# A change to a kernel

A Trainium2 kernel in Tile. Each change is traced through the code before it is run; then its result is given, and at the end why.

## The inputs

From the reference program:

~~~python
D_MODEL = 1024
BATCH = 1
SEQ = 256
DEPTH = 2
D_MIX = D_MODEL
D_FF = 2816
NSA_HEADS = 8
NSA_KV_GROUPS = 2
NSA_HEAD_DIM = 64
NSA_GROUP_SIZE = NSA_HEADS // NSA_KV_GROUPS
NSA_OUT = NSA_HEADS * NSA_HEAD_DIM
NSA_KV_DIM = NSA_KV_GROUPS * NSA_HEAD_DIM
CMP_BLOCK = 32
CMP_STRIDE = 16
SLC_BLOCK = 64
SLC_TOPK = 8
WINDOW = 512
Q_BLOCK = 128
POOL_WINDOWS = (2, 4, 8, 16)
POOL_GROUPS = 4
POOL_GROUP_DIM = 64
POOL_DIM = POOL_GROUPS * POOL_GROUP_DIM
GLA_HEADS = 4
GLA_KEY_DIM = 32
GLA_VAL_DIM = 64
GLA_GATE_RANK = 16
GLA_TAU = 16.0
GLA_CHUNK = 64
GLA_QK = GLA_HEADS * GLA_KEY_DIM
GLA_OUT = GLA_HEADS * GLA_VAL_DIM
IN_SPLITS = (NSA_OUT, NSA_KV_DIM, NSA_KV_DIM, NSA_KV_DIM, NSA_KV_DIM, NSA_KV_DIM, NSA_KV_DIM,
             3 * NSA_HEADS, POOL_DIM, GLA_QK, GLA_QK, GLA_OUT, GLA_GATE_RANK, GLA_OUT)
D_IN = NSA_OUT + 6 * NSA_KV_DIM + 3 * NSA_HEADS + POOL_DIM + 2 * GLA_QK + 2 * GLA_OUT + GLA_GATE_RANK
ALPHA = (2.0 * DEPTH) ** 0.25
LN_EPS = 1e-5
def setup_inputs(seed=0):
    out = dict(first_inputs(seed))
    for name, value in second_inputs(seed + 1).items():
        if name != "x":
            out[name + "_2"] = value
    return out
def setup_inputs(seed=0):
    import zlib
    import numpy as np
    out = dict(_drawn_inputs(seed))
    spreads = {}
    factors = {'gla_ba': 4.08, 'gla_norm_g': 3.192}
    for name, (base, spread) in spreads.items():
        noise = np.random.default_rng([zlib.crc32(name.encode()), seed]).standard_normal(out[name].shape)
        drawn = base * np.exp(spread * noise) if base else spread * noise
        out[name] = __import__('jax').numpy.asarray(drawn.astype(out[name].dtype))
    for name, factor in factors.items():
        out[name] = (out[name] * factor).astype(out[name].dtype)
    return out
~~~

## The kernel

This version passes the check below. Parts that the changes do not touch are left out, as marked.

~~~python
import math
from contextlib import contextmanager
import numpy as np
import concourse.bass as bass
import concourse.tile as tile
from concourse import mybir
from concourse._compat import with_exitstack
F32 = mybir.dt.float32
F32R = mybir.dt.float32r
BF16 = mybir.dt.bfloat16
I32 = mybir.dt.int32
AF = mybir.ActivationFunctionType
ALU = mybir.AluOpType
AX = mybir.AxisListType
PSUM = bass.MemoryType.PSUM
P = 128
T = 256
NT = 2
D = 1024
KD = D // P
HB = 512
ALPHA = 4.0 ** 0.25
LN_EPS = 1e-5
UNIT = 2048
ALL3 = (slice(None),) * 3
POOL_WINDOWS = (2, 4, 8, 16)
NEG = -1e30
LEVELS = (2, 4, 8, 16, 32, 64, 128)
ROPE_THETA = np.float32(500000.0)
RMS_EPS = 1e-6
def host_consts():
    i = np.arange(P)
    tok = np.arange(T)
    parts = {"eye": np.eye(P)}
    parts["causal"] = np.where(i[None, :] <= i[:, None], 0.0, NEG)
    ends = 16 * np.arange(16) + 31
    cmpm = np.where((ends[None, :] <= tok[:, None]) & (np.arange(16)[None, :] < 15), 0.0, NEG)
    parts["cmpm"] = np.concatenate([np.tile(cmpm[t * P:(t + 1) * P], (1, 4)) for t in range(NT)], axis=1)
# ... lines 39 to 69 left out
    parts["last"] = np.tile(i[:, None] == P - 1, (1, P))
# ... lines 71 to 76 left out
    at, pos = 0, {}
    for k, v in parts.items():
        pos[k] = (at, v.shape[1])
        at += v.shape[1]
    return np.concatenate([v.astype(np.float32) for v in parts.values()], axis=1), pos
class Core:
    def __init__(self, ctx, tc, aps):
        self.tc, self.nc, self.a = tc, tc.nc, aps
        pool = lambda name, bufs, **k: ctx.enter_context(tc.tile_pool(name=name, bufs=bufs, **k))
        self.cp = pool("cp", 1)
        self.raw = pool("raw", 2)
        self.wp = pool("wp", 3)
        self.xp = pool("xp", 1)
        self.sp = pool("sp", 4)
        self.pm = pool("pm", 4, space=PSUM)
        nc = self.nc
        self.pos = aps["pos"]
        self.eye = self.const("eye")
        with self.phase("init", 2):
            self.init()
    def init(self):
        nc = self.nc
        self.eyeb = self.cp.tile([P, P], BF16, name="eyeb")
        nc.vector.tensor_copy(self.eyeb, self.eye)
        self.causal = self.cp.tile([P, P], BF16, name="causal")
        self.cmpm = self.cp.tile([P, 2 * 64], BF16, name="cmpm")
        self.glam = self.cp.tile([P, P], I32, name="glam")
# ... lines 104 to 107 left out
        self.chunkm = self.cp.tile([P, P], BF16, name="chunkm")
        nc.vector.tensor_copy(self.chunkm, self.const("chunkm", tmp=True))
        self.after = self.cp.tile([P, 2 * P], BF16, name="after")
        nc.vector.tensor_copy(self.after, self.const("after", tmp=True))
        self.sel = self.cp.tile([24, 8, P], BF16, name="sel")
# ... lines 113 to 115 left out
    def const_ap(self, name):
        at, n = self.pos[name]
        return self.a["consts"][:, at:at + n]
    def const(self, name, tmp=False):
        at, n = self.pos[name]
        t = self.t4([P, n], name) if tmp else self.cp.tile([P, n], F32, name="c_" + name)
        self.nc.sync.dma_start(t, self.a["consts"][:, at:at + n])
        return t
    @contextmanager
    def phase(self, name, t4=0, t2=0, t1=0, npy=4):
        with self.tc.tile_pool(name=name, bufs=1) as p, self.tc.tile_pool(name=name + "_ps", bufs=4, space=PSUM) as ps:
            old = getattr(self, "gp", None), getattr(self, "nt", None), getattr(self, "py", None), getattr(self, "npy", 4)
            self.gp, self.nt, self.py, self.npy = p, (t4, t2, t1), ps, npy
            yield p
            self.gp, self.nt, self.py, self.npy = old
    def t4(self, shape, name, dt=F32):
        return self.gp.tile(shape, dt, tag="t4", name=name, bufs=self.nt[0])
    def t2(self, shape, name, dt=F32):
        return self.gp.tile(shape, dt, tag="t2", name=name, bufs=self.nt[1])
    def t1(self, shape, name, dt=F32):
        return self.gp.tile(shape, dt, tag="t1", name=name, bufs=self.nt[2])
    def s(self, shape, name):
        return self.sp.tile(shape, F32, tag="s", name=name, bufs=36)
    def ps(self, name="pm"):
        return self.pm.tile([P, HB], F32, tag="pm", name=name)
    def psy(self, name="py", tag="py"):
        return self.py.tile([P, HB], F32, tag=tag, name=name, bufs=self.npy if tag == "py" else 4 - self.npy)
    def unit(self, parts, shape):
        nc = self.nc
        n = shape[0] * shape[1]
        raw = self.raw.tile([P, UNIT], F32, name="raw")
        hi = self.wp.tile([P, UNIT], F32R, name="whi")
        lo = self.wp.tile([P, UNIT], F32R, name="wlo")
        v = lambda t: t[:, :n].rearrange("p (a b) -> p a b", a=shape[0])
        for ix, src in parts:
            nc.sync.dma_start(v(raw)[ix], src)
        nc.scalar.activation(hi[:, :n], raw[:, :n], AF.Copy)
        nc.vector.tensor_tensor(lo[:, :n], raw[:, :n], hi[:, :n].bitcast(F32), op=ALU.subtract)
        return v(hi), v(lo)
    def kcols(self, w, c0, n):
        return w[:, c0:c0 + n].rearrange("(k p) c -> p k c", p=P)
    def kunit(self, w, c0, n):
        return self.unit([(ALL3, self.kcols(w, c0, n))], (KD, n))
    def runit(self, w, r0, nr):
        return self.unit([(ALL3, w[r0:r0 + nr * P, :].rearrange("(a p) c -> p a c", p=P))], (nr, D))
    def mm_b(self, out, w, x, c0, n=P):
        nc = self.nc
        (wh, wl), (xh, xl) = w, x
        for k in range(KD):
            for i, (a, b) in enumerate(((wh, xh), (wh, xl), (wl, xh))):
                nc.tensor.matmul(out, a[:, k, c0:c0 + n], b[:, k, :], start=(k == 0 and i == 0),
                                 stop=(k == KD - 1 and i == 2))
    def mm_a(self, out, x, t, w, c0, n):
        nc = self.nc
        (wh, wl), (xh, xl) = w, x
        ts = slice(t * P, (t + 1) * P)
        for k in range(KD):
            for i, (a, b) in enumerate(((xh, wh), (xh, wl), (xl, wh))):
                nc.tensor.matmul(out, a[:, k, ts], b[:, k, c0:c0 + n], start=(k == 0 and i == 0),
                                 stop=(k == KD - 1 and i == 2))
    def split(self, hi, lo, src):
        nc = self.nc
        nc.scalar.activation(hi, src, AF.Copy)
        nc.vector.tensor_tensor(lo, src, hi.bitcast(F32), op=ALU.subtract)
    def new_xT(self):
        return (self.xp.tile([P, KD, T], F32R, name="xTh"), self.xp.tile([P, KD, T], F32R, name="xTl"))
    def to_xT(self, xT, x, t):
        nc = self.nc
        for half in range(2):
            ps = self.psy()
            for j in range(4):
                k = 4 * half + j
                nc.tensor.transpose(ps[:, j * P:(j + 1) * P], x[:, k * P:(k + 1) * P], self.eye)
            s = slice(4 * half, 4 * half + 4)
            ts = slice(t * P, (t + 1) * P)
            self.split(xT[0][:, s, ts], xT[1][:, s, ts], ps.rearrange("p (k t) -> p k t", k=4))
    def rows(self, src, n, name):
        t = self.t4([P, n], name)
        self.nc.sync.dma_start(t, bass.AP(tensor=src.tensor, offset=src.offset, ap=[[0, P], [1, n]]))
        return t
    def rstd(self, var, eps, n=1, scale=1.0):
        nc = self.nc
        t = lambda name: self.s([P, n], name)
        v, y, h, e = t("rv"), t("ry"), t("rh"), t("re")
        nc.vector.tensor_scalar(v, var, scale, eps, op0=ALU.mult, op1=ALU.add)
        nc.vector.tensor_scalar(y.bitcast(I32), v.bitcast(I32), -0.5, float(0x5F3759DF), op0=ALU.mult, op1=ALU.add)
        nc.vector.tensor_scalar(h, v, -0.5, None, op0=ALU.mult)
        for _ in range(3):
            if n == 1:
                nc.vector.scalar_tensor_tensor(e, y, y, h, op0=ALU.mult, op1=ALU.mult)
            else:
                nc.vector.tensor_tensor(e, y, y, op=ALU.mult)
                nc.vector.tensor_tensor(e, e, h, op=ALU.mult)
            nc.vector.scalar_tensor_tensor(y, e, 1.5, y, op0=ALU.add, op1=ALU.mult)
        return y
    def rows_of(self, cols):
        nc = self.nc
        b = self.sp.tile([P, 3, 8], BF16, tag="s", name="parts", bufs=36)
        d = self.s([P, 8], "rest")
        nc.vector.tensor_copy(b[:, 0], cols)
        nc.vector.tensor_tensor(d, cols, b[:, 0], op=ALU.subtract)
        nc.vector.tensor_copy(b[:, 1], d)
        nc.vector.tensor_tensor(d, d, b[:, 1], op=ALU.subtract)
        nc.vector.tensor_copy(b[:, 2], d)
        ps = self.py.tile([24, P], BF16, tag="py", name="pr", bufs=self.npy)
        nc.tensor.transpose(ps, b.rearrange("p a q -> p (a q)"), self.eyeb)
        r = self.sp.tile([24, P], BF16, name="rows", bufs=4)
        nc.vector.tensor_copy(r, ps)
        return r
    def ln(self, x, ys, coef, g, b, xT):
        nc = self.nc
        for t in range(NT):
            v = self.t4([P, D], "lnv")
            st = self.s([P, 2, 6], "st")
            ax = self.t4([P, D], "ax")
            nc.gpsimd.tensor_scalar(ax, x[:, t], ALPHA, None, op0=ALU.mult)
            for h in range(2):
                s = slice(h * HB, (h + 1) * HB)
                nc.vector.scalar_tensor_tensor(v[:, s], ys[t][h], coef, ax[:, s], op0=ALU.mult, op1=ALU.add)
                nc.vector.bn_stats(st[:, h], v[:, s])
            mv = self.s([P, 2], "mv")
            nc.vector.bn_aggr(mv, st)
            r = self.rstd(mv[:, 1:2], LN_EPS)
            nc.vector.tensor_scalar(v, v, mv[:, 0:1], r, op0=ALU.subtract, op1=ALU.mult)
            nc.vector.tensor_tensor(v, v, g, op=ALU.mult)
            nc.vector.tensor_tensor(x[:, t], v, b, op=ALU.add)
            self.to_xT(xT, x[:, t], t)
    def down(self, ys, h, w, first, last):
        nc = self.nc
        (hh, hl), (wh, wl) = h, w
        nj = wh.shape[1]
        for j in range(nj):
            for t in range(NT):
                ts = slice(t * P, (t + 1) * P)
                for i, (a, b) in enumerate(((hh, wh), (hh, wl), (hl, wh))):
                    for q in range(2):
                        nc.tensor.matmul(ys[t][q], a[:, j, ts], b[:, j, q * HB:(q + 1) * HB],
                                         start=(first and j == 0 and i == 0), stop=(last and j == nj - 1 and i == 2))
    def new_ys(self):
        return [[self.ps("ys") for _ in range(2)] for _ in range(NT)]
    def swiglu(self, xT, wg, wu, wd, F):
        nc = self.nc
        nch = F // 256
        ys = self.new_ys()
        pend = None
        for c in range(nch):
            g = self.kunit(wg, c * 256, 256)
            u = self.kunit(wu, c * 256, 256)
            pg = self.psy()
            pu = self.psy()
            for j in range(2):
                self.mm_b(pg[:, j * T:(j + 1) * T], g, xT, j * P)
            for j in range(2):
                self.mm_b(pu[:, j * T:(j + 1) * T], u, xT, j * P)
            s = self.t2([P, HB], "hs")
            nc.scalar.activation(s, pg, AF.Silu)
            nc.vector.tensor_tensor(s, s, pu, op=ALU.mult)
            hh = self.t2([P, HB], "hh", F32R)
            hl = self.t2([P, HB], "hl", F32R)
            self.split(hh, hl, s)
            v = lambda q: q.rearrange("p (j t) -> p j t", j=2)
            if pend:
                self.down(*pend)
            w = self.runit(wd, c * 256, 2)
            pend = (ys, (v(hh), v(hl)), w, c == 0, c == nch - 1)
        self.down(*pend)
        return ys
GQ, GG, GR, DH = 128, 2, 4, 64
def token_mix(c, xT, l):
    with c.phase(f"mix{l}", 6, 14, 16):
        return token_mix_in(c, xT, l)
def token_mix_in(c, xT, l):
    nc, a = c.nc, c.a
    W = a["w_in"][l]
    oh = c.xp.tile([P, KD, T], F32R, name="moh")
    ol = c.xp.tile([P, KD, T], F32R, name="mol")
# ... lines 292 to 300 left out
    pm = c.ps()
# ... lines 302 to 304 left out
    pg = c.ps()
# ... lines 306 to 314 left out
    nc.scalar.activation(ab, ab, AF.Exp, scale=-1.0)
    nc.scalar.activation(ab, ab, AF.Ln, bias=1.0)
# ... lines 317 to 328 left out
    nc.scalar.activation(eb, bc, AF.Exp, scale=1.0 / 16)
    nc.scalar.activation(en, bc, AF.Exp, scale=-1.0 / 16)
# ... lines 331 to 360 left out
    S = [c.t1([P, 256], f"S{n}") for n in range(4)]
# ... lines 362 to 378 left out
        ts = slice(t * P, (t + 1) * P)
        pa = c.ps()
        nc.tensor.matmul(pa, kt[:, ts], qbd[:, t].rearrange("p h i -> p (h i)"), start=True, stop=True)
        at = c.t2([P, 4, P], "at")
# ... lines 383 to 391 left out
        sq = c.t1([P, 256], "sq")
        nc.scalar.activation(sq, po[:, :256], AF.Square)
        ss = c.s([P, 4], "ss")
        nc.vector.tensor_reduce(ss, sq.rearrange("p (h v) -> p h v", h=4), axis=AX.X, op=ALU.add)
        rs = c.rstd(ss, 1e-6, 4, 1.0 / 64)
        on = c.t1([P, 256], "on")
# ... lines 398 to 405 left out
    for half in range(2):
# ... lines 407 to 413 left out
    def kv(name, c0):
        u = c.kunit(W, c0, 256)
        p1 = c.ps()
        c.mm_b(p1[:, :T], u, xT, 0)
        kT[name] = c.t1([P, T], "k" + name)
        nc.scalar.activation(kT[name], p1[:, :T], AF.Copy)
        p2 = c.ps()
        for t in range(NT):
            c.mm_a(p2[:, t * P:(t + 1) * P], xT, t, u, P, P)
        vt[name] = c.t1([P, NT, P], "v" + name)
        nc.vector.tensor_copy(vt[name], p2[:, :T].rearrange("p (t c) -> p t c", t=NT))
    poT = [c.psy("poT") for _ in range(NT)]
    def attend(br, t, name, first):
        k, v = kT[name], vt[name]
        L = (t + 1) * P
        nh = 512 // L
        ts = slice(t * P, (t + 1) * P)
# ... lines 431 to 474 left out
    Z = c.t4([P, 2, 2, T], "Z")
# ... lines 476 to 482 left out
        w1 = c.t4([P, 16, 64], "w1")
        dma(w1, a["cmp_w1"][l, i].rearrange("(j p) h -> p j h", p=P))
        w2 = c.t1([64, 64], "w2")
# ... lines 486 to 517 left out
        ts = slice(t * P, (t + 1) * P)
        pc = c.t1([P, 8, 16], "pc")
        nm = c.s([P, 8], "nmc")
# ... lines 521 to 549 left out
    band_t = c.gp.tile([P, 12 * P], F32, name="band")
# ... lines 551 to 558 left out
    uu = c.kunit(W, 1304, 256)
    pu = c.ps()
# ... lines 561 to 564 left out
    pp = c.ps()
# ... lines 566 to 575 left out
    py = c.ps()
    for j in range(2):
        nc.tensor.matmul(py[:, j * T:(j + 1) * T], pw[:, j, :], pd[:, j, :], start=True, stop=True)
    for j in range(2):
        s = slice(j * T, (j + 1) * T)
        nc.scalar.activation(oh[:, 4 + j], py[:, s], AF.Copy, scale=psc[:, j:j + 1])
        nc.vector.scalar_tensor_tensor(ol[:, 4 + j], py[:, s], psc[:, j:j + 1], oh[:, 4 + j].bitcast(F32), op0=ALU.mult,
                                       op1=ALU.subtract)
    return oh, ol
def nsa_rows(w, j):
    return [((slice(g * 64, g * 64 + 64), slice(None), slice(None)),
             w[g * 256 + 2 * j * 64:g * 256 + 2 * j * 64 + 128, :].rearrange("(r p) c -> p r c", p=64)) for g in range(2)]
def out_proj(c, o, units):
    ys = c.new_ys()
    oh, ol = o
    for i, (b, w) in enumerate(units):
        c.down(ys, (oh[:, b:b + 2], ol[:, b:b + 2]), w(), i == 0, i == len(units) - 1)
    return ys
def rms_in(c, x, g, xT):
    nc = c.nc
    for t in range(NT):
        sq = c.t4([P, D], "sq")
        ss = c.s([P, 1], "ss")
        nc.scalar.activation(sq, x[:, t], AF.Square, accum_out=ss)
        r = c.rstd(ss, RMS_EPS, 1, 1.0 / D)
        nc.vector.scalar_tensor_tensor(sq, x[:, t], r, g, op0=ALU.mult, op1=ALU.mult)
        c.to_xT(xT, sq, t)
def rms_out(c, x, ys, g):
    nc = c.nc
    for t in range(NT):
        sq = c.t4([P, D], "sq")
        s2 = c.s([P, 2], "s2")
        for h in range(2):
            nc.scalar.activation(sq[:, h * HB:(h + 1) * HB], ys[t][h], AF.Square, accum_out=s2[:, h:h + 1])
        ss = c.s([P, 1], "ss")
        nc.vector.tensor_tensor(ss, s2[:, 0:1], s2[:, 1:2], op=ALU.add)
        r = c.rstd(ss, RMS_EPS, 1, 1.0 / D)
        for h in range(2):
            s = slice(h * HB, (h + 1) * HB)
            nc.vector.scalar_tensor_tensor(sq[:, s], ys[t][h], r, g[:, s], op0=ALU.mult, op1=ALU.mult)
        nc.vector.tensor_tensor(x[:, t], x[:, t], sq, op=ALU.add)
def mlp(c, xT, w1, w2):
    nc = c.nc
    nch = 4 * D // 256
    ys = c.new_ys()
    pend = None
    for i in range(nch):
        u = c.kunit(w1, i * 256, 256)
        pu = c.psy()
        for j in range(2):
            c.mm_b(pu[:, j * T:(j + 1) * T], u, xT, j * P)
        s = c.t2([P, HB], "hs")
        nc.scalar.activation(s, pu, AF.Relu)
        nc.vector.tensor_tensor(s, s, s, op=ALU.mult)
        hh = c.t2([P, HB], "hh", F32R)
        hl = c.t2([P, HB], "hl", F32R)
        c.split(hh, hl, s)
        v = lambda q: q.rearrange("p (j t) -> p j t", j=2)
        if pend:
            c.down(*pend)
        pend = (ys, (v(hh), v(hl)), c.runit(w2, i * 256, 2), i == 0, i == nch - 1)
    c.down(*pend)
    return ys
def new_mo(c):
    return (c.xp.tile([P, KD, T], F32R, name="moh"), c.xp.tile([P, KD, T], F32R, name="mol"))
def bcast(c, src, n, name, off=0):
    t = c.t4([P, n], name) if n > 256 else c.t1([P, n], name)
    c.nc.sync.dma_start(t, bass.AP(tensor=src.tensor, offset=src.offset + off, ap=[[0, P], [1, n]]))
    return t
def log1pexp(c, out, ab, n):
    c.nc.scalar.activation(out, ab, AF.Exp, scale=-1.0)
    c.nc.scalar.activation(out, out, AF.Ln, bias=1.0)
def gdn(c, xT, j):
    with c.phase(f"gdn{j}", npy=2) as mp:
        return gdn_in(c, xT, j, mp)
def gdn_in(c, xT, j, mp):
    nc, a = c.nc, c.a
    W = a["gdn_w_in_2"][j]
    oh, ol = new_mo(c)
    dma = nc.sync.dma_start
    def m(shape, name, bufs=1, dt=F32):
        return mp.tile(shape, dt, name=name, bufs=bufs)
# ... lines 658 to 669 left out
    bias = c.s([16, 1], "bias")
    coef = c.s([16, 1], "coef")
# ... lines 672 to 678 left out
    pg = c.ps()
# ... lines 680 to 686 left out
    nc.vector.tensor_scalar(gx, gx, coef, None, op0=ALU.mult)
    nc.vector.tensor_tensor_scan(gx[:8], reset2, gx[:8], 0.0, op0=ALU.mult, op1=ALU.add)
    pg = c.psy()
# ... lines 690 to 703 left out
        ps = c.ps()
# ... lines 705 to 714 left out
    def project(f):
        kq = m([P, 2, 4, T], "kq", 2)
        vT = m([P, 4, T], "vT", 2)
        for i, b0 in ((0, 8), (1, 0)):
            for r in range(2):
                conv_silu(b0 + 4 * f + 2 * r, kq[:, i, 2 * r:2 * r + 2])
        for r in range(2):
            conv_silu(16 + 4 * f + 2 * r, vT[:, 2 * r:2 * r + 2])
        return kq, vT
    def inverse(f, kq):
        hs = slice(4 * f, 4 * f + 4)
# ... lines 726 to 735 left out
        ln = m([P, 2, 8], "ln")
# ... lines 737 to 751 left out
        E = m([P, 8, 2, P], "E", 2)
        rows = [c.rows_of(row[:, i]) for i in range(2)]
# ... lines 754 to 768 left out
        AT = E[:, :, 0, :]
        flat = lambda x: x.rearrange("p m z -> p (m z)")
        both = (0, 1)
        def level(z):
            def one(g):
                ct = m([P, 4, P], "ct", 4)
                nc.gpsimd.tensor_tensor(ct, AT[:, 4 * g:4 * g + 4],
                                        levels[:, None, z * P:(z + 1) * P].to_broadcast([P, 4, P]), op=ALU.mult)
                return ct
            return [one(g) for g in both]
# ... lines 779 to 820 left out
        def flip(x, name):
            o = [m([P, 4, P], name, 2) for g in both]
            for g in both:
                ps = c.psy(tag="pi")
                for q in range(4):
                    nc.tensor.transpose(ps[:, q * P:(q + 1) * P], x[g][:, q, :], c.eye)
                nc.scalar.activation(o[g], mats(ps, 4), AF.Copy)
            return o
# ... lines 829 to 835 left out
    def values(f, kq, vT, xi, E, ex, kst):
# ... lines 837 to 853 left out
        def four(f, evac=None, name=None):
            ps = c.psy()
            for h in range(4):
                f(h, ps[:, h * P:(h + 1) * P])
            if evac is None:
                return mats(ps, 4)
            o = m([P, 4, P], name)
            if evac == "v":
                nc.vector.tensor_copy(o, mats(ps, 4))
            else:
                nc.scalar.activation(o, mats(ps, 4), AF.Copy)
            return o
# ... lines 866 to 868 left out
        S = four(lambda h, o: mm(o, ks[:, h], vn[:, h]), "a", "S")
# ... lines 870 to 889 left out
    def gates(f):
        zs = []
        for p in (2 * f, 2 * f + 1):
            u = c.kunit(W, 3072 + 256 * p, 256)
            ps = c.ps()
            for t in range(NT):
                c.mm_a(ps[:, t * 256:(t + 1) * 256], xT, t, u, 0, 256)
            z = m([P, 4, P], "z", 2)
            nc.scalar.activation(z, mats(ps, 4), AF.Silu)
            nc.gpsimd.tensor_tensor(z, z, ng[:, None, :].to_broadcast([P, 4, P]), op=ALU.mult)
            zs.append(z.rearrange("p (t h) v -> p h t v", t=2))
        return zs
    def finish(f, o1, zs):
        for r in range(2):
            pt = c.psy()
            for h in range(2):
                nc.vector.tensor_tensor(o1[:, 2 * r + h], o1[:, 2 * r + h], zs[r][:, h], op=ALU.mult)
                for t in range(NT):
                    q = h * 2 + t
                    nc.tensor.transpose(pt[:, q * P:(q + 1) * P], o1[:, 2 * r + h, t, :], c.eye)
            b = slice(4 * f + 2 * r, 4 * f + 2 * r + 2)
            c.split(oh[:, b, :], ol[:, b, :], pt.rearrange("p (h t) -> p h t", h=2))
# ... lines 912 to 920 left out
    return oh, ol
def mlstm(c, xT, j):
    with c.phase(f"mlstm{j}", 4, 10, 16):
        return mlstm_in(c, xT, j)
def mlstm_in(c, xT, j):
    nc, a = c.nc, c.a
    W = a["mlstm_w_in_2"][j]
    oh, ol = new_mo(c)
# ... lines 929 to 938 left out
    pm = c.ps()
# ... lines 940 to 950 left out
    F = c.t1([8, T], "F")
    one = c.t1([8, T], "one")
    nc.vector.memset(one, 1.0)
    nc.vector.tensor_tensor_scan(F, one, fr, 0.0, op0=ALU.mult, op1=ALU.add)
# ... lines 955 to 959 left out
    pg = c.ps()
# ... lines 961 to 970 left out
    va = c.gp.tile([P, NT, 8, 132], F32, name="va")
    nc.gpsimd.memset(va[:, :, :, 128:129], 1.0)
    def quad(p):
        qk = c.t4([P, 2, 2, T], "qk")
        for i in range(2):
            u = c.kunit(W, i * 512 + p * 256, 256)
            ps = c.ps()
            for b in range(2):
                c.mm_b(ps[:, b * T:(b + 1) * T], u, xT, b * P)
            nc.scalar.activation(qk[:, i], ps.rearrange("p (b t) -> p b t", b=2), AF.Copy)
        return qk
    def vals(p):
        u = c.kunit(W, 1024 + 256 * p, 256)
        ps = c.ps()
        for t in range(NT):
            c.mm_a(ps[:, t * 256:(t + 1) * 256], xT, t, u, 0, 256)
        for t in range(NT):
            nc.scalar.activation(va[:, t, 2 * p:2 * p + 2, :P], ps[:, t * 256:(t + 1) * 256].rearrange("p (h v) -> p h v", h=2),
                                 AF.Copy)
    def ogate(p):
        u = c.kunit(W, 2048 + 256 * p, 256)
        ps = c.ps()
        for t in range(NT):
            c.mm_a(ps[:, t * 256:(t + 1) * 256], xT, t, u, 0, 256)
        z = c.t2([P, NT, 2, P], "z")
        nc.scalar.activation(z, ps.rearrange("p (t h v) -> p t h v", t=2, h=2), AF.Sigmoid)
        for t in range(NT):
            nc.gpsimd.tensor_tensor(z[:, t], z[:, t], ng[:, p * 256:(p + 1) * 256].rearrange("p (h v) -> p h v", h=2),
                                    op=ALU.mult)
        return z
    def head(h, qk):
        b, rows = (h % 4) // 2, slice((h % 2) * 64, (h % 2) * 64 + 64)
# ... lines 1003 to 1008 left out
        E = c.t2([P, 3, P], "E")
# ... lines 1010 to 1014 left out
        st = c.t2([P, 3, P], "st")
# ... lines 1016 to 1031 left out
        sq = c.t1([P, 2, P], "sqm")
        nc.scalar.activation(sq, ho, AF.Square)
        s2 = c.s([P, 2], "s2m")
        nc.vector.tensor_reduce(s2, sq, axis=AX.X, op=ALU.add)
# ... lines 1036 to 1053 left out
    return oh, ol
def diff(c, xT, j, lambda_init):
    with c.phase(f"diff{j}", 2, 16, 8):
        return diff_in(c, xT, j, lambda_init)
def diff_in(c, xT, j, lambda_init):
    nc, a = c.nc, c.a
    W = a["diff_w_in_2"][j]
    oh, ol = new_mo(c)
# ... lines 1062 to 1073 left out
    nc.vector.tensor_scalar(ngs, ng, 1.0 - lambda_init, None, op0=ALU.mult)
    def rope_T(u, name, scale):
        ps = c.ps()
        for t in range(NT):
# ... lines 1078 to 1099 left out
    for p in range(4):
# ... lines 1101 to 1103 left out
        ps = c.ps()
# ... lines 1105 to 1110 left out
        for t in range(NT):
            L = (t + 1) * P
# ... lines 1113 to 1147 left out
        sq = c.t2([P, 4, P], "dsq")
        nc.scalar.activation(sq, p3, AF.Square)
        s4 = c.s([P, 4], "ds4")
        nc.vector.tensor_reduce(s4, sq, axis=AX.X, op=ALU.add)
        r = c.rstd(s4, RMS_EPS, 4, 1.0 / P)
        o4 = o.rearrange("p h t v -> p (h t) v")
        nc.vector.tensor_tensor(o4, p3, r[:, :, None].to_broadcast([P, 4, P]), op=ALU.mult)
        nc.vector.tensor_tensor(o4, o4, ngs[:, None, :].to_broadcast([P, 4, P]), op=ALU.mult)
        pt = c.ps()
        for m in range(4):
            nc.tensor.transpose(pt[:, m * P:(m + 1) * P], o4[:, m, :], c.eye)
        c.split(oh[:, 2 * p:2 * p + 2, :], ol[:, 2 * p:2 * p + 2, :], pt.rearrange("p (h t) -> p h t", h=2))
    return oh, ol
@with_exitstack
def tile_two_blocks(ctx, tc, aps, out, first=0, last=99):
    nc = tc.nc
    c = Core(ctx, tc, aps)
    x = c.cp.tile([P, NT, D], F32, name="x")
    nc.sync.dma_start(x, aps["x"][0].rearrange("(t p) d -> p t d", p=P))
    xT = c.new_xT()
    with c.phase("first"):
        for t in range(NT):
            c.to_xT(xT, x[:, t], t)
    for l in range(2):
        for s in range(3):
            if not first <= 3 * l + s < last:
                continue
            o = token_mix(c, xT, l) if s == 1 else None
            with c.phase(f"a{l}{s}", 8, 8):
                g = c.rows(aps["ln_g"][l, s], D, "lng")
                b = c.rows(aps["ln_b"][l, s], D, "lnb")
                if s == 1:
                    W = aps["w_out"][l]
                    ys = out_proj(c, o, [(b0, (lambda b0=b0: c.runit(W, b0 * P, 2))) for b0 in (4, 6)] +
                                  [(2 * j, (lambda j=j: c.unit(nsa_rows(W, j), (2, D)))) for j in range(2)])
                    coef = 1.0
                else:
                    i = s // 2
                    ys = c.swiglu(xT, aps["ffn_wg"][l, i], aps["ffn_wu"][l, i], aps["ffn_wd"][l, i], 2816)
                    coef = 0.5
                xT = c.new_xT()
                c.ln(x, ys, coef, g, b, xT)
    ng2 = aps["norm_g_2"]
    for i in range(4):
        kind, j = i % 3, i // 3
        for half in range(2):
            if not first <= 6 + 2 * i + half < last:
                continue
            with c.phase(f"b{i}{half}", 8, 8):
                g0 = c.rows(ng2[i, 2 * half], D, "g0")
                xT = c.new_xT()
                rms_in(c, x, g0, xT)
                g1 = c.rows(ng2[i, 2 * half + 1], D, "g1")
                if half:
                    ys = mlp(c, xT, aps["mlp_w1_2"][i], aps["mlp_w2_2"][i])
                    rms_out(c, x, ys, g1)
            if not half:
                if kind == 0:
                    o, W = gdn(c, xT, j), aps["gdn_w_out_2"][j]
                elif kind == 1:
                    o, W = mlstm(c, xT, j), aps["mlstm_w_out_2"][j]
                else:
                    o, W = diff(c, xT, j, 0.8 - 0.6 * math.exp(-0.3 * i)), aps["diff_w_out_2"][j]
                with c.phase(f"c{i}", 8, 8):
                    g1 = c.rows(ng2[i, 2 * half + 1], D, "g1")
                    ys = out_proj(c, o, [(b, (lambda b=b, W=W: c.runit(W, b * P, 2))) for b in range(0, 8, 2)])
                    rms_out(c, x, ys, g1)
    nc.sync.dma_start(out[0].rearrange("(t p) d -> p t d", p=P), x)
_INS = ["x", "ln_g", "ln_b", "ffn_wg", "ffn_wu", "ffn_wd", "w_in", "w_out", "cmp_pe", "cmp_w1", "cmp_w2", "pool_w",
        "pool_scale", "gla_wa2", "gla_ba", "gla_norm_g", "norm_g_2", "mlp_w1_2", "mlp_w2_2", "gdn_w_in_2", "gdn_conv_2",
        "gdn_a_log_2", "gdn_dt_bias_2", "gdn_norm_g_2", "gdn_w_out_2", "mlstm_w_in_2", "mlstm_gate_b_2",
        "mlstm_norm_g_2", "mlstm_w_out_2", "diff_w_in_2", "diff_lambda_2", "diff_norm_g_2", "diff_w_out_2"]
_OUT = ((1, T, D), "float32")
def kernel(**inputs):
    import concourse.bacc as bacc
    from concourse.bass_utils import run_bass_kernel_spmd
    nc = bacc.Bacc("TRN2", target_bir_lowering=False, num_devices=1)
    consts, pos = host_consts()
    arrays, aps = {}, {"pos": pos}
    for name in _INS + ["consts"]:
        v = np.ascontiguousarray(inputs[name] if name in inputs else consts)
        arrays[f"in_{name}_dram"] = v
        aps[name] = nc.dram_tensor(f"in_{name}_dram", v.shape, mybir.dt.from_np(v.dtype), kind="ExternalInput").ap()
    out = nc.dram_tensor("out_0_dram", _OUT[0], mybir.dt.from_np(np.dtype(_OUT[1])), kind="ExternalOutput").ap()
# ... lines 1232 to 1236 left out
~~~

## The check

Each version is built for the chip and then run in the instruction-level simulator with its race detector on. The run must end, and the outputs must be finite and agree with the reference within bounds. A version can fail by a data race, a semaphore race, a deadlock, NaN or inf, wrong values, a read of memory that it has not written, or a refusal by the build. The simulator fills memory that was never written with NaN and refuses most reads of bytes that still belong to an earlier tile. Tile gives a tile its slot at its first write; tiles of one tag take their slots in the order in which the code first writes them, while other ready work may be reordered; a deadlock over slots is found when the kernel is built. The race detector takes semaphore waits and drains, with what follows from them, as order. Queue order serves between TensorE's matmuls and transposes, except in the row-tile case below; on another engine it does not order a compute instruction's write after an earlier compute instruction's read, whatever the distance. It also counts as data races, when nothing orders them, two engines on one PSUM bank and 32-partition quadrant, reads included; two matmuls from different row tiles of one tiling mode into one bank and quadrant; and two Pool instructions in which different Q7 cores both read or both write the same 16 partitions, the cores being counted from each operand's start partition. A wait on an engine's compute instruction covers its earlier compute instructions. Most reads of SBUF or PSUM bytes last written under another tensor's name are refused, padding included.

## Change 1, to the kernel above

~~~diff
--- before.py
+++ after.py
@@ -22,6 +22,8 @@
 ALPHA = 4.0 ** 0.25
 LN_EPS = 1e-5
 UNIT = 2048
+NA_GLU = 2
+NA_MLP = 3
 ALL3 = (slice(None),) * 3
 POOL_WINDOWS = (2, 4, 8, 16)
 NEG = -1e30
@@ -86,6 +88,7 @@
         self.cp = pool("cp", 1)
         self.raw = pool("raw", 2)
         self.wp = pool("wp", 3)
+        self.wx = None
         self.xp = pool("xp", 1)
         self.sp = pool("sp", 4)
         self.pm = pool("pm", 4, space=PSUM)
@@ -128,6 +131,12 @@
             self.gp, self.nt, self.py, self.npy = p, (t4, t2, t1), ps, npy
             yield p
             self.gp, self.nt, self.py, self.npy = old
+    @contextmanager
+    def more_weights(self, name):
+        with self.tc.tile_pool(name=name, bufs=2) as p:
+            self.wx, self.wn = p, 0
+            yield
+            self.wx = None
     def t4(self, shape, name, dt=F32):
         return self.gp.tile(shape, dt, tag="t4", name=name, bufs=self.nt[0])
     def t2(self, shape, name, dt=F32):
@@ -144,8 +153,12 @@
         nc = self.nc
         n = shape[0] * shape[1]
         raw = self.raw.tile([P, UNIT], F32, name="raw")
-        hi = self.wp.tile([P, UNIT], F32R, name="whi")
-        lo = self.wp.tile([P, UNIT], F32R, name="wlo")
+        wp = self.wp
+        if self.wx is not None:
+            wp = self.wx if self.wn % 5 >= 3 else wp
+            self.wn += 1
+        hi = wp.tile([P, UNIT], F32R, name="whi")
+        lo = wp.tile([P, UNIT], F32R, name="wlo")
         v = lambda t: t[:, :n].rearrange("p (a b) -> p a b", a=shape[0])
         for ix, src in parts:
             nc.sync.dma_start(v(raw)[ix], src)
@@ -222,64 +235,130 @@
         r = self.sp.tile([24, P], BF16, name="rows", bufs=4)
         nc.vector.tensor_copy(r, ps)
         return r
-    def ln(self, x, ys, coef, g, b, xT):
-        nc = self.nc
-        for t in range(NT):
-            v = self.t4([P, D], "lnv")
-            st = self.s([P, 2, 6], "st")
-            ax = self.t4([P, D], "ax")
-            nc.gpsimd.tensor_scalar(ax, x[:, t], ALPHA, None, op0=ALU.mult)
-            for h in range(2):
-                s = slice(h * HB, (h + 1) * HB)
-                nc.vector.scalar_tensor_tensor(v[:, s], ys[t][h], coef, ax[:, s], op0=ALU.mult, op1=ALU.add)
-                nc.vector.bn_stats(st[:, h], v[:, s])
-            mv = self.s([P, 2], "mv")
-            nc.vector.bn_aggr(mv, st)
-            r = self.rstd(mv[:, 1:2], LN_EPS)
-            nc.vector.tensor_scalar(v, v, mv[:, 0:1], r, op0=ALU.subtract, op1=ALU.mult)
-            nc.vector.tensor_tensor(v, v, g, op=ALU.mult)
-            nc.vector.tensor_tensor(x[:, t], v, b, op=ALU.add)
-            self.to_xT(xT, x[:, t], t)
-    def down(self, ys, h, w, first, last):
+    def ln(self, x, t, ys, coef, g, b):
+        nc = self.nc
+        v = self.gp.tile([P, D], F32, name="lnv", bufs=2)
+        ax = self.gp.tile([P, D], F32, name="ax", bufs=2)
+        st = self.s([P, 2, 6], "st")
+        nc.gpsimd.tensor_scalar(ax, x[:, t], ALPHA, None, op0=ALU.mult)
+        for h in range(2):
+            s = slice(h * HB, (h + 1) * HB)
+            nc.vector.scalar_tensor_tensor(v[:, s], ys[t][h], coef, ax[:, s], op0=ALU.mult, op1=ALU.add)
+            nc.vector.bn_stats(st[:, h], v[:, s])
+        mv = self.s([P, 2], "mv")
+        nc.vector.bn_aggr(mv, st)
+        nm = self.s([P, 1], "nm")
+        nc.scalar.activation(nm, mv[:, 0:1], AF.Copy, scale=-1.0)
+        for h in range(2):
+            s = slice(h * HB, (h + 1) * HB)
+            nc.scalar.activation(v[:, s], v[:, s], AF.Identity, bias=nm)
+        r = self.rstd(mv[:, 1:2], LN_EPS)
+        for h in range(2):
+            s = slice(h * HB, (h + 1) * HB)
+            nc.vector.scalar_tensor_tensor(v[:, s], v[:, s], r, g[:, s], op0=ALU.mult, op1=ALU.mult)
+            nc.vector.tensor_tensor(x[:, t, s], v[:, s], b[:, s], op=ALU.add)
+    def rms_out(self, x, t, ys, g):
+        nc = self.nc
+        sq = self.gp.tile([P, D], F32, name="sq", bufs=2)
+        s2 = self.s([P, 2], "s2")
+        for h in range(2):
+            nc.scalar.activation(sq[:, h * HB:(h + 1) * HB], ys[t][h], AF.Square, accum_out=s2[:, h:h + 1])
+        ss = self.s([P, 1], "ss")
+        nc.vector.tensor_tensor(ss, s2[:, 0:1], s2[:, 1:2], op=ALU.add)
+        r = self.rstd(ss, RMS_EPS, 1, 1.0 / D)
+        for h in range(2):
+            s = slice(h * HB, (h + 1) * HB)
+            nc.vector.scalar_tensor_tensor(sq[:, s], ys[t][h], r, g[:, s], op0=ALU.mult, op1=ALU.mult)
+            nc.vector.tensor_tensor(x[:, t, s], x[:, t, s], sq[:, s], op=ALU.add)
+    def rms_in(self, x, t, g, xT):
+        nc = self.nc
+        sq = self.gp.tile([P, D], F32, name="sq", bufs=2)
+        s2 = self.s([P, 2], "s2")
+        for h in range(2):
+            s = slice(h * HB, (h + 1) * HB)
+            nc.scalar.activation(sq[:, s], x[:, t, s], AF.Square, accum_out=s2[:, h:h + 1])
+        ss = self.s([P, 1], "ss")
+        nc.vector.tensor_tensor(ss, s2[:, 0:1], s2[:, 1:2], op=ALU.add)
+        r = self.rstd(ss, RMS_EPS, 1, 1.0 / D)
+        for h in range(2):
+            s = slice(h * HB, (h + 1) * HB)
+            nc.vector.scalar_tensor_tensor(sq[:, s], x[:, t, s], r, g[:, s], op0=ALU.mult, op1=ALU.mult)
+        self.to_xT(xT, sq, t)
+    def down_j(self, ys, h, w, j, t, first, last):
         nc = self.nc
         (hh, hl), (wh, wl) = h, w
-        nj = wh.shape[1]
-        for j in range(nj):
-            for t in range(NT):
-                ts = slice(t * P, (t + 1) * P)
-                for i, (a, b) in enumerate(((hh, wh), (hh, wl), (hl, wh))):
-                    for q in range(2):
-                        nc.tensor.matmul(ys[t][q], a[:, j, ts], b[:, j, q * HB:(q + 1) * HB],
-                                         start=(first and j == 0 and i == 0), stop=(last and j == nj - 1 and i == 2))
+        ts = slice(t * P, (t + 1) * P)
+        for i, (a, b) in enumerate(((hh, wh), (hh, wl), (hl, wh))):
+            for q in range(2):
+                nc.tensor.matmul(ys[t][q], a[:, j, ts], b[:, j, q * HB:(q + 1) * HB], start=(first and i == 0),
+                                 stop=(last and i == 2))
+    def downs(self, ys, units, first, last, tiles=(0, 1)):
+        for t in tiles:
+            for i, (h, w) in enumerate(units):
+                nj = w[0].shape[1]
+                for j in range(nj):
+                    self.down_j(ys, h, w, j, t, first and i == 0 and j == 0, last and i == len(units) - 1 and j == nj - 1)
     def new_ys(self):
         return [[self.ps("ys") for _ in range(2)] for _ in range(NT)]
-    def swiglu(self, xT, wg, wu, wd, F):
-        nc = self.nc
-        nch = F // 256
-        ys = self.new_ys()
-        pend = None
+    def h_tiles(self):
+        f = lambda name: self.gp.tile([P, HB], F32R, name=name, bufs=5)
+        return f("hh"), f("hl")
+    def tok_to_feat(self, s):
+        ps = self.psy()
+        for j in range(2):
+            for t in range(NT):
+                m = j * 2 + t
+                self.nc.tensor.transpose(ps[:, m * P:(m + 1) * P], s[:, t * 256 + j * P:t * 256 + (j + 1) * P], self.eye)
+        return ps
+    def ffn(self, nch, na, up, wd, post):
+        nd = 3
+        v = lambda q: q.rearrange("p (j t) -> p j t", j=2)
+        ys, pend, started = None, [], False
         for c in range(nch):
-            g = self.kunit(wg, c * 256, 256)
-            u = self.kunit(wu, c * 256, 256)
-            pg = self.psy()
-            pu = self.psy()
+            s = up(c, c < na)
+            hh, hl = self.h_tiles()
+            self.split(hh, hl, self.tok_to_feat(s) if c < na else s)
+            if na - 1 <= c <= nch - nd:
+                ys = ys or self.new_ys()
+                for p in pend:
+                    self.downs(ys, [p], not started, False)
+                    started = True
+                pend = []
+            pend.append(((v(hh), v(hl)), self.runit(wd, c * 256, 2)))
+        for t in range(NT):
+            self.downs(ys, pend, False, True, (t,))
+            post(t, ys)
+    def products(self, u, xT, a, ps):
+        if a:
+            for t in range(NT):
+                self.mm_a(ps[:, t * 256:(t + 1) * 256], xT, t, u, 0, 256)
+        else:
             for j in range(2):
-                self.mm_b(pg[:, j * T:(j + 1) * T], g, xT, j * P)
-            for j in range(2):
-                self.mm_b(pu[:, j * T:(j + 1) * T], u, xT, j * P)
-            s = self.t2([P, HB], "hs")
-            nc.scalar.activation(s, pg, AF.Silu)
-            nc.vector.tensor_tensor(s, s, pu, op=ALU.mult)
-            hh = self.t2([P, HB], "hh", F32R)
-            hl = self.t2([P, HB], "hl", F32R)
-            self.split(hh, hl, s)
-            v = lambda q: q.rearrange("p (j t) -> p j t", j=2)
-            if pend:
-                self.down(*pend)
-            w = self.runit(wd, c * 256, 2)
-            pend = (ys, (v(hh), v(hl)), w, c == 0, c == nch - 1)
-        self.down(*pend)
-        return ys
+                self.mm_b(ps[:, j * T:(j + 1) * T], u, xT, j * P)
+    def swiglu(self, xT, wg, wu, wd, F, post):
+        nc = self.nc
+        def up(c, a):
+            pp = []
+            for w in (wg, wu):
+                u = self.kunit(w, c * 256, 256)
+                pp.append(self.ps() if a else self.psy())
+                self.products(u, xT, a, pp[-1])
+            s = self.gp.tile([P, HB], F32, name="hs", bufs=3)
+            nc.scalar.activation(s, pp[0], AF.Silu)
+            nc.vector.tensor_tensor(s, s, pp[1], op=ALU.mult)
+            return s
+        self.ffn(F // 256, NA_GLU, up, wd, post)
+    def mlp(self, xT, w1, w2, post):
+        nc = self.nc
+        def up(c, a):
+            u = self.kunit(w1, c * 256, 256)
+            ps = self.ps() if a else self.psy()
+            self.products(u, xT, a, ps)
+            s = self.gp.tile([P, HB], F32, name="hs", bufs=3)
+            nc.scalar.activation(s, ps, AF.Relu)
+            nc.vector.tensor_tensor(s, s, s, op=ALU.mult)
+            return s
+        self.ffn(4 * D // 256, NA_MLP, up, w2, post)
 GQ, GG, GR, DH = 128, 2, 4, 64
 def token_mix(c, xT, l):
     with c.phase(f"mix{l}", 6, 14, 16):
@@ -585,57 +664,13 @@
 def nsa_rows(w, j):
     return [((slice(g * 64, g * 64 + 64), slice(None), slice(None)),
              w[g * 256 + 2 * j * 64:g * 256 + 2 * j * 64 + 128, :].rearrange("(r p) c -> p r c", p=64)) for g in range(2)]
-def out_proj(c, o, units):
+def out_proj(c, o, units, post):
     ys = c.new_ys()
     oh, ol = o
-    for i, (b, w) in enumerate(units):
-        c.down(ys, (oh[:, b:b + 2], ol[:, b:b + 2]), w(), i == 0, i == len(units) - 1)
-    return ys
-def rms_in(c, x, g, xT):
-    nc = c.nc
+    uu = [((oh[:, b:b + 2], ol[:, b:b + 2]), w()) for b, w in units]
     for t in range(NT):
-        sq = c.t4([P, D], "sq")
-        ss = c.s([P, 1], "ss")
-        nc.scalar.activation(sq, x[:, t], AF.Square, accum_out=ss)
-        r = c.rstd(ss, RMS_EPS, 1, 1.0 / D)
-        nc.vector.scalar_tensor_tensor(sq, x[:, t], r, g, op0=ALU.mult, op1=ALU.mult)
-        c.to_xT(xT, sq, t)
-def rms_out(c, x, ys, g):
-    nc = c.nc
-    for t in range(NT):
-        sq = c.t4([P, D], "sq")
-        s2 = c.s([P, 2], "s2")
-        for h in range(2):
-            nc.scalar.activation(sq[:, h * HB:(h + 1) * HB], ys[t][h], AF.Square, accum_out=s2[:, h:h + 1])
-        ss = c.s([P, 1], "ss")
-        nc.vector.tensor_tensor(ss, s2[:, 0:1], s2[:, 1:2], op=ALU.add)
-        r = c.rstd(ss, RMS_EPS, 1, 1.0 / D)
-        for h in range(2):
-            s = slice(h * HB, (h + 1) * HB)
-            nc.vector.scalar_tensor_tensor(sq[:, s], ys[t][h], r, g[:, s], op0=ALU.mult, op1=ALU.mult)
-        nc.vector.tensor_tensor(x[:, t], x[:, t], sq, op=ALU.add)
-def mlp(c, xT, w1, w2):
-    nc = c.nc
-    nch = 4 * D // 256
-    ys = c.new_ys()
-    pend = None
-    for i in range(nch):
-        u = c.kunit(w1, i * 256, 256)
-        pu = c.psy()
-        for j in range(2):
-            c.mm_b(pu[:, j * T:(j + 1) * T], u, xT, j * P)
-        s = c.t2([P, HB], "hs")
-        nc.scalar.activation(s, pu, AF.Relu)
-        nc.vector.tensor_tensor(s, s, s, op=ALU.mult)
-        hh = c.t2([P, HB], "hh", F32R)
-        hl = c.t2([P, HB], "hl", F32R)
-        c.split(hh, hl, s)
-        v = lambda q: q.rearrange("p (j t) -> p j t", j=2)
-        if pend:
-            c.down(*pend)
-        pend = (ys, (v(hh), v(hl)), c.runit(w2, i * 256, 2), i == 0, i == nch - 1)
-    c.down(*pend)
-    return ys
+        c.downs(ys, uu, True, True, (t,))
+        post(t, ys)
 def new_mo(c):
     return (c.xp.tile([P, KD, T], F32R, name="moh"), c.xp.tile([P, KD, T], F32R, name="mol"))
 def bcast(c, src, n, name, off=0):
@@ -1158,61 +1193,72 @@
             nc.tensor.transpose(pt[:, m * P:(m + 1) * P], o4[:, m, :], c.eye)
         c.split(oh[:, 2 * p:2 * p + 2, :], ol[:, 2 * p:2 * p + 2, :], pt.rearrange("p (h t) -> p h t", h=2))
     return oh, ol
+def sublayers(aps):
+    first = [("ffn", l, 0) if s == 0 else ("ffn", l, 1) if s == 2 else ("mix", l, 0) for l in range(2) for s in range(3)]
+    second = [k for i in range(4) for k in ((("gdn", "mlstm", "diff")[i % 3], i, i // 3), ("mlp", i, 0))]
+    return first + second
 @with_exitstack
 def tile_two_blocks(ctx, tc, aps, out, first=0, last=99):
     nc = tc.nc
     c = Core(ctx, tc, aps)
     x = c.cp.tile([P, NT, D], F32, name="x")
-    nc.sync.dma_start(x, aps["x"][0].rearrange("(t p) d -> p t d", p=P))
+    for t in range(NT):
+        nc.sync.dma_start(x[:, t], aps["x"][0, t * P:(t + 1) * P, :])
+    subs = list(enumerate(sublayers(aps)))[first:last]
+    ng2 = aps["norm_g_2"]
+    def gains(n):
+        r = []
+        if n < 6:
+            r = [c.rows(aps[k][n // 3, n % 3], D, k) for k in ("ln_g", "ln_b")]
+        else:
+            r = [c.rows(ng2[(n - 6) // 2, 2 * (n % 2) + 1], D, "g1")]
+        if n + 1 >= 6 and n + 1 < 14:
+            r.append(c.rows(ng2[(n - 5) // 2, 2 * ((n + 1) % 2)], D, "g0"))
+        return r
+    def ender(n, g, xT):
+        def post(t, ys):
+            if n < 6:
+                c.ln(x, t, ys, 1.0 if n % 3 == 1 else 0.5, g[0], g[1])
+            else:
+                c.rms_out(x, t, ys, g[0])
+            if n == subs[-1][0]:
+                nc.sync.dma_start(out[0, t * P:(t + 1) * P, :], x[:, t])
+            elif n + 1 < 6:
+                c.to_xT(xT, x[:, t], t)
+            else:
+                c.rms_in(x, t, g[-1], xT)
+        return post
     xT = c.new_xT()
-    with c.phase("first"):
+    with c.phase("first", 2):
         for t in range(NT):
-            c.to_xT(xT, x[:, t], t)
-    for l in range(2):
-        for s in range(3):
-            if not first <= 3 * l + s < last:
-                continue
-            o = token_mix(c, xT, l) if s == 1 else None
-            with c.phase(f"a{l}{s}", 8, 8):
-                g = c.rows(aps["ln_g"][l, s], D, "lng")
-                b = c.rows(aps["ln_b"][l, s], D, "lnb")
-                if s == 1:
-                    W = aps["w_out"][l]
-                    ys = out_proj(c, o, [(b0, (lambda b0=b0: c.runit(W, b0 * P, 2))) for b0 in (4, 6)] +
-                                  [(2 * j, (lambda j=j: c.unit(nsa_rows(W, j), (2, D)))) for j in range(2)])
-                    coef = 1.0
-                else:
-                    i = s // 2
-                    ys = c.swiglu(xT, aps["ffn_wg"][l, i], aps["ffn_wu"][l, i], aps["ffn_wd"][l, i], 2816)
-                    coef = 0.5
-                xT = c.new_xT()
-                c.ln(x, ys, coef, g, b, xT)
-    ng2 = aps["norm_g_2"]
-    for i in range(4):
-        kind, j = i % 3, i // 3
-        for half in range(2):
-            if not first <= 6 + 2 * i + half < last:
-                continue
-            with c.phase(f"b{i}{half}", 8, 8):
-                g0 = c.rows(ng2[i, 2 * half], D, "g0")
-                xT = c.new_xT()
-                rms_in(c, x, g0, xT)
-                g1 = c.rows(ng2[i, 2 * half + 1], D, "g1")
-                if half:
-                    ys = mlp(c, xT, aps["mlp_w1_2"][i], aps["mlp_w2_2"][i])
-                    rms_out(c, x, ys, g1)
-            if not half:
-                if kind == 0:
-                    o, W = gdn(c, xT, j), aps["gdn_w_out_2"][j]
-                elif kind == 1:
-                    o, W = mlstm(c, xT, j), aps["mlstm_w_out_2"][j]
-                else:
-                    o, W = diff(c, xT, j, 0.8 - 0.6 * math.exp(-0.3 * i)), aps["diff_w_out_2"][j]
-                with c.phase(f"c{i}", 8, 8):
-                    g1 = c.rows(ng2[i, 2 * half + 1], D, "g1")
-                    ys = out_proj(c, o, [(b, (lambda b=b, W=W: c.runit(W, b * P, 2))) for b in range(0, 8, 2)])
-                    rms_out(c, x, ys, g1)
-    nc.sync.dma_start(out[0].rearrange("(t p) d -> p t d", p=P), x)
+            if first < 6:
+                c.to_xT(xT, x[:, t], t)
+            else:
+                c.rms_in(x, t, c.rows(ng2[(first - 6) // 2, 2 * (first % 2)], D, "g0"), xT)
+    for n, (kind, l, j) in subs:
+        o = None
+        if kind == "mix":
+            o = token_mix(c, xT, l)
+            W = aps["w_out"][l]
+            units = [(b, (lambda b=b: c.runit(W, b * P, 2))) for b in (4, 6)]
+            units += [(2 * i, (lambda i=i: c.unit(nsa_rows(W, i), (2, D)))) for i in range(2)]
+        elif kind in ("gdn", "mlstm", "diff"):
+            if kind == "diff":
+                o, W = diff(c, xT, j, 0.8 - 0.6 * math.exp(-0.3 * l)), aps["diff_w_out_2"][j]
+            else:
+                o, W = (gdn if kind == "gdn" else mlstm)(c, xT, j), aps[kind + "_w_out_2"][j]
+            units = [(b, (lambda b=b: c.runit(W, b * P, 2))) for b in range(0, 8, 2)]
+        with c.phase(f"p{n}", 3), c.more_weights(f"w{n}"):
+            g = gains(n)
+            xn = c.new_xT()
+            post = ender(n, g, xn)
+            if o is not None:
+                out_proj(c, o, units, post)
+            elif kind == "ffn":
+                c.swiglu(xT, aps["ffn_wg"][l, j], aps["ffn_wu"][l, j], aps["ffn_wd"][l, j], 2816, post)
+            else:
+                c.mlp(xT, aps["mlp_w1_2"][l], aps["mlp_w2_2"][l], post)
+            xT = xn
 _INS = ["x", "ln_g", "ln_b", "ffn_wg", "ffn_wu", "ffn_wd", "w_in", "w_out", "cmp_pe", "cmp_w1", "cmp_w2", "pool_w",
         "pool_scale", "gla_wa2", "gla_ba", "gla_norm_g", "norm_g_2", "mlp_w1_2", "mlp_w2_2", "gdn_w_in_2", "gdn_conv_2",
         "gdn_a_log_2", "gdn_dt_bias_2", "gdn_norm_g_2", "gdn_w_out_2", "mlstm_w_in_2", "mlstm_gate_b_2",
~~~

### Trace

1. The diff, hunk by hunk.
- Constants `NA_GLU = 2` and `NA_MLP = 3` are added, with the field `self.wx`.
- `more_weights` opens a second weight pool with `bufs=2`. `unit` sends unit `wn` there when `wn % 5 >= 3`, under tags `whi` and `wlo`.
- `ln`, `rms_out` and `rms_in` become methods working on one token tile. Scratch moves from `t4` to tags `lnv`, `ax` and `sq`, two slots each.
- `down` becomes `down_j` and `downs`. `ffn` delays the down products. `products` gives early chunks a token-major form in `pm` banks, and `tok_to_feat` transposes it back in a `psy` bank.
- `out_proj` loads all its units, then finishes tile 0 before tile 1.
- The driver becomes one list of 14 sublayers, each phase with `t4` = 3. x is loaded and stored by halves.

2. n = 6..13 alternates a mixer and mlp, with l = i and, for the mixers, j = i // 3.
- For n = 7, g1 is `ng2[0, 3]` and the next g0 is `ng2[(7-5)//2, 2*(8%2)]` = `ng2[1, 0]`. For n = 6, the next g0 is `ng2[0, 2]`. For n = 5 it is `ng2[0, 0]`. These match the removed loops.
- n = 13 takes no g0, since n + 1 = 14.
- diff receives `math.exp(-0.3 * l)` with l = 2, the old i.
- The most gain rows arise at n = 5 (`ln_g`, `ln_b`, `g0`), which is three in three `t4` slots. No other `t4` request occurs inside `p{n}`, so holding them all phase blocks nobody.

3. Accumulation flags in swiglu (nch = 11, na = 2, nd = 3).
- c = 0: no flush, pend = [d0].
- c = 1: `1 <= 1 <= 8`, `new_ys`, and `downs(ys, [d0], True, False)` sets start for both t at j = 0, i = 0. pend = [d1].
- c = 5: flushes d4 with start False.
- c = 8: flushes d7. c = 9 and 10 do not flush, so pend ends as [d8, d9, d10].
- The tail runs all three for t = 0 with stop on the last, then `post(0)`, then t = 1.
Each chunk enters each of the four banks once, with one start per bank. In mlp (16 chunks, na = 3), c = 2 flushes d0 and d1. Only d0 has start, because `started = True` comes after it. The tail is d13, d14, d15. In `out_proj`, start is at i = 0, j = 0 per t, and each t has its own pair of banks. Sums are complete.

4. Does the token-major branch give the right layout? `mm_a(ps[:, t*256:(t+1)*256], xT, t, u, 0, 256)` puts tokens on partitions, 256 features per t. `tok_to_feat` sends `s[:, t*256 + j*P ...]` to block m = 2j + t. The view `"p (j t) -> p j t"` with j = 2 places feature block j at 256j and token t at 128t within it, which is what `a[:, j, ts]` reads. The second t's start matmul clears the bank's bits; the Trainium skill says the PSUM `first_mm` clears bits and not data. Group t = 0 has finished its 24 matmuls by then, so nothing is lost.

5. PSUM slots. `pm` has four banks and the phase's `py` four, eight in all. In swiglu, c = 0 and c = 1 take four `pm` tiles. Are any still needed when `ys` is first written? Both pairs are consumed by Silu and the multiply in `up`, ahead of the flush at c = 1. In mlp, three `pm` tiles are consumed before the flush at c = 2. Chunks with c >= na use `psy`, so no later `self.ps()` contends with the four live `ys`. First writes go ys[0][0], ys[0][1], ys[1][0], ys[1][1], matching allocation. Post uses `psy` only. There is no cycle.

6. Weight slots. Swiglu units are g = 3c, u = 3c+1, d = 3c+2. At the tail, d8 = 26 (mod 1, `wp`), g9 = 27 (2, `wp`), u9 = 28 (3, `wx`), d9 = 29 (4, `wx`), g10 = 30, u10 = 31, d10 = 32 (all `wp`).
- d8 stays live in `wp` across g10 and u10. Can u10 get a slot? The three `wp` slots hold u8, d8, g9. u8 and g9 end with their products, leaving two free slots, taken by g10 and u10. d10 follows once one of them is used.
- Strict rotation would put u10 on d8's slot. Slots come from a free pool. Even then, d8's down products need only `hh` of chunk 8 and `ys`, not u10, and may be issued earlier as ready work.
- `wx`: d7 (23) was flushed at c = 8 and g8 (24) used, so u9 and d9 have room.
mlp tail: d13 = 27 `wp`, u14 = 28 `wx`, d14 = 29 `wx`, u15 = 30 and d15 = 31 `wp`. At most two tail units sit in `wp`, and u15 is consumed before them. `out_proj` holds units 0, 1, 2 in `wp` and 3 in `wx`: four needed, five available. No cycle.

7. Other slots. `hh` and `hl` have five slots with at most three pending plus the next. `hs` has three, each ended by `split` or the transposes. `sq` is shared by `rms_out` and `rms_in`, used one after the other. `xn` shares the single slot of `xTh` with the old xT. Its first write is in `post(0)`, after every `up` in code order, so it waits only on earlier matmuls. For n = 13 `xn` is never written and hence takes no slot by the stated rule.

8. New operands. `nm` is a ScalarE Copy with scale -1.0 of `mv[:, 0:1]`, then Identity with a [P,1] bias over v in SBUF. The Trainium skill gives ACTIVATE `func(scale * in + bias)` with a per-partition pointer bias, and lists identity in every table set. Result: (v - mean) * r * g + b, as before. `scalar_tensor_tensor` reads `ys` as its one PSUM tensor, and the other reads lie in SBUF at partition 0. GpSimd's `ax` touches SBUF only. `s2` halves are both written before their sum. bn_stats reads v before ScalarE overwrites it, and that cross-engine hazard is on tracked tiles.

9. SBUF total, which is tightest at n = 5 because `lnv`, `ax` and `sq` coexist.
- Phase: `t4` 12288, `hh` + `hl` 20480, `hs` 6144, `lnv` + `ax` + `sq` 24576, giving 63488. `wx`: 4 × 8192 = 32768.
- Base: `raw` 16384, `wp` 49152, `xp` (four tiles) 32768, x 8192, giving 106496.
- Sum so far: 202752. Against about 208 KiB, about 10,000 remain.
- Printed `cp` tiles: eye 512, eyeb 256, causal 256, cmpm 256, glam 512, chunkm 256, after 512, sel 2048, giving 4608.
- `s`: 48 bytes at most among printed tiles, 64 padded, × 36 = 2304. `rows` 1024.
- Total 210688, leaving about 2,100 bytes.
Lines of `init` and some `s` tiles are left out, so the exact total cannot be formed, but the printed tiles fit.

10. Boundaries. `more_weights` closes before the next mixer, with `wx` back to None, and `w()` is called inside it. The removed whole-x store is replaced by one DMA per t after `x[:, t, s]` is written in both halves; both rows are stored at n = 13. x's halves are each loaded before their `to_xT`.

11. Weighing. No printed line gives a race, a wrong sum or an unwritten read. The riskiest new access is u10's weight tile while d8 is held; the free `wp` slot left by g9 closes it. The remaining risk is the narrow SBUF margin at n = 5, and next to it the never-written `xn` of n = 13. The forecast is that the version passes.

Verdict before the run: it passes the check (chance of passing: 75 in 100).

### Result

The version passed the check.

## Why change 1 passed

A near version deadlocked:

~~~text
DeadlockException: Deadlock detected!
Tile pm_12798 (needed by I-12799, InstMatmult from kernel.py::187) is waiting for a slot of tag 'pm' (without tag= or offset=, a tile's tag is its name) of pool 'pm' (bufs=4); all of that tag's slots are held by ys_12758, ys_12759, ys_12760, ys_12761.
Tile whi_13068 (needed by I-13071, InstActivation from kernel.py::165) is waiting for a slot of tag 'whi' (without tag= or offset=, a tile's tag is its name) of pool 'w7' (bufs=2); all of that tag's slots are held by whi_12793, whi_12982.
[cut]
~~~

From that version to this one:

~~~diff
--- before.py
+++ after.py
@@ -319,8 +319,10 @@
             hh, hl = self.h_tiles()
             self.split(hh, hl, self.tok_to_feat(s) if c < na else s)
-            if len(pend) == 1 and c <= nch - nd:
+            if na - 1 <= c <= nch - nd:
                 ys = ys or self.new_ys()
-                self.downs(ys, pend, not started, False)
-                pend, started = [], True
+                for p in pend:
+                    self.downs(ys, [p], not started, False)
+                    started = True
+                pend = []
             pend.append(((v(hh), v(hl)), self.runit(wd, c * 256, 2)))
         for t in range(NT):
~~~

The easiest place to break is the four-bank tag `pm`, which serves both the early chunks (`self.ps() if a else self.psy()`) and the four `ys` accumulators from `new_ys`. The `ys` tiles are first written in the first `downs` and are read by `post` at the end, so from that flush on no `pm` slot comes free. The deciding rule, that a tile takes its slot at first write and a tag has `bufs` slots, comes from the stated Tile behaviour and the message. No early chunk may therefore follow the first flush.

`if na - 1 <= c <= nch - nd` keeps that. In `mlp`, `NA_MLP = 3`: the products of chunks 0, 1 and 2 use `pm`, and the flush at c = 2 comes after the last of them.

The near version tested `len(pend) == 1`, true at c = 1, so `ys` took all four banks before chunk 2 asked for one. The message shows this: `pm_12798` waits while `ys_12758` to `ys_12761` hold every slot. Pool `w7` is n = 7, the first `mlp`. In `swiglu`, `NA_GLU = 2` makes both conditions flush first at c = 1, when no early chunk remains. The `whi_13068` wait is likely a consequence.

On a chip. No chip run of this version is shown, and a pass in the simulator leaves that open.

The trace in hindsight. The forecast was right. Step 5 decided it: "three `pm` tiles are consumed before the flush at c = 2" is exactly what the near version lacked. Step 3 supplied the flush trips. Recounted: swiglu's tail is d8, d9, d10 and mlp's d13, d14, d15; the `wp`/`wx` indices hold; the SBUF sum is 202752 + 7936 = 210688, leaving about 2,100 bytes. Step 11 named u10's weight tile as riskiest, while the fault nearest by was the `pm` one. The pass settles both doubts left there: space sufficed at n = 5, and the unwritten `xn` of n = 13 did no harm. Step 9's total counted printed tiles only, without the left-out lines of `init`, as it said.

To carry over. When accumulation is delayed and its accumulators take every slot of a PSUM tag that earlier temporaries share, find the trip at which the accumulators are first written and check, for every caller's constants, that no later trip requests that tag before they are released.
